# Transformer layers mixing several attention types, gated recurrence, convolution and MLPs

A Trainium2 kernel in raw Bass, and a series of changes to it. Each change is traced through the code, then its result is given.

The kernel runs five hand-written engine streams that are ordered only by named semaphores. The sync queue streams weight units into the four slots of `raw`; the Scalar engine copies each unit into `whi` and the Vector engine writes the remainder into `wlo`, both rings of eight slots. The Tensor engine forms each weight product from three matmuls on these high and low parts, and the Scalar engine's `evac` moves finished PSUM banks into views of one shared `arena`. Between the units the engines interleave attention steps, a gated recurrence, a convolution and the gated mixing of branches in `mix`. Semaphores such as `used`, `evac`, `lo_done`, `mixed` and `hg_sg` count finished instructions, and `link` makes an engine wait for its own previous result.

## The inputs

The reference program's inputs, by name, type and shape:

~~~text
x: float32 [1, 256, 1024]
rel_bias: float32 [32, 8]
hgrn_lb: float32 [1, 512]
ln_mix_g: float32 [1, 1024]
w_in: float32 [1, 1024, 7748]
q_norm_g: float32 [1, 64]
k_norm_g: float32 [1, 64]
hgrn_norm_g: float32 [1, 128]
conv_w: float32 [1, 3, 512]
w_up_attn: float32 [1, 512, 1024]
w_up_hgrn: float32 [1, 512, 1024]
w_up_conv: float32 [1, 512, 1024]
w_out: float32 [1, 1024, 1024]
ln_mlp_g: float32 [1, 1024]
w_mlp_up: float32 [1, 1024, 4096]
w_mlp_down: float32 [1, 4096, 1024]
positions_2: int32 [1, 256]
norm_mix_2: float32 [2, 1024]
norm_mlp_2: float32 [2, 1024]
norm_final_2: float32 [1024]
w_in_ab_2: float32 [1, 1024, 3080]
b_forget_2: float32 [1, 8]
rel_bias_2: float32 [1, 8, 320]
w_out_ab_2: float32 [1, 1024, 1024]
w_in_cd_2: float32 [1, 1024, 2208]
q_norm_2: float32 [1, 384]
kv_norm_2: float32 [1, 256]
w_uq_2: float32 [1, 384, 768]
w_ukv_2: float32 [1, 256, 1024]
w_out_cd_2: float32 [1, 1024, 1024]
w_up_2: float32 [2, 1024, 4096]
w_down_2: float32 [2, 4096, 1024]
~~~

## The kernel

This version passes the check below. Parts that the changes do not touch are left out, as marked.

~~~python
from contextlib import ExitStack
import concourse.bass as bass
import numpy as np
from concourse import mybir
F32 = mybir.dt.float32
F32R = mybir.dt.float32r
I32 = mybir.dt.int32
ALU = mybir.AluOpType
ACT = mybir.ActivationFunctionType
AX = mybir.AxisListType
P = 128
S = 256
TT = S // P
D = 1024
KT = D // P
UNIT = 1024
RAW = 4
RING = 8
LEAD = 6
EPS = 1e-6
NEG = -1e30
TAKEN = -3e38
FF = 4096
GROUP = 512
NG = FF // GROUP
HB = 32
NHB = S // HB
def plan():
    jobs, u, pair = {}, 0, 0
    def add(name, kind, cols, nkt):
        nonlocal u, pair
        kpu = KT if kind == "F" else min(nkt, UNIT // cols)
        n = cols // P if kind == "F" else -(-nkt // kpu)
        jobs[name] = dict(kind=kind, cols=cols, nkt=nkt, kpu=kpu, u0=u, n=n, pair=pair % 2)
        u += n
        pair += 1
    def mlp(i):
        nonlocal u, pair
        jobs[f"mlp{i}"] = dict(kind="M", u0=u, n=NG * 8, pair=pair % 2)
        u += NG * 8
        pair += NG
# ... lines 42 to 69 left out
JOBS, UNITS = plan()
C_ID, C_FLIP, C_TRI, C_ONE, C_NSUF, C_NONE, C_Z, C_CM, C_Z2, C_CK, C_ST, C_BD = (P * i for i in range(12))
C_OH = 12 * P
C_FREQ = C_OH + 384
C_BLK = C_FREQ + 16
N_CONST = C_BLK + 4
G_MIX, G_MLP, G_N2, G_M2 = 0, 8, 16, 32
G_Q, G_K, G_CONV, G_CQ, G_CKV, G_H, G_BF = 48, 49, 50, 62, 65, 67, 195
N_SMALL = 203
TURN = []
# ... lines 80 to 86 left out
MAGIC = 1.5 * 2.0**23
ARENA = 20240
def model(nc, stream, const, small, pos, relb, rb2, gfin, x_in, scratch, out):
    with ExitStack() as ctx:
        def sb(name, shape, dt=F32):
            return ctx.enter_context(nc.sbuf_tensor(name, shape, dt))
        sems = {}
        def sem(name):
            if name not in sems:
                sems[name] = ctx.enter_context(nc.semaphore(name))
            return sems[name]
# ... lines 98 to 102 left out
        Y = [sb("y_hi", [P, 2, 4, S], F32R), sb("y_lo", [P, 2, 4, S], F32R)]
# ... lines 104 to 109 left out
        ps = ctx.enter_context(nc.psum_tensor("ps", [P, 8, 512], F32))
        W0, W1, W2, W3 = 4, 5, 6, 7
        at = [0]
        def area(n, start=None):
            if start is not None:
                at[0] = start
            v = arena[:, at[0]:at[0] + n]
            at[0] += n
            assert at[0] <= ARENA, at[0]
            return v
        def c3(ap, **k):
            return ap.rearrange("p (a b) -> p a b", **k)
        def cs(col, n=P):
            return cst[:, col:col + n]
        hz = c3(area(1024, 0), a=4)
# ... lines 125 to 148 left out
        ATT_END = at[0]
# ... lines 150 to 213 left out
        def last_unit(name):
            return JOBS[name]["u0"] + JOBS[name]["n"] - 1
# ... lines 216 to 224 left out
        NORMS = ("n_mix", "n_mlp0", "n_ab", "n_mlp1", "n_cd", "n_mlp2")
        GAIN = (G_MIX, G_MLP, G_N2, G_M2, G_N2 + 8, G_M2 + 8)
        @block.sync
        def _(sp):
            sp.dma_start(x[:], x_in.rearrange("(t p) d -> p t d", p=P)).then_inc(sem("x_in"), 16)
            sp.dma_start(cst[:], const).then_inc(sem("c_in"), 16)
            sp.dma_start(sml[:], small).then_inc(sem("c_in"), 16)
            def load(u):
                if u >= RAW:
                    sp.wait_ge(sem("lo_done"), u - RAW + 1)
                sp.dma_start(raw[:, u % RAW, :], stream[u]).then_inc(sem(f"ld{u % RAW}"), 16)
            for u in range(RAW):
                load(u)
            sp.dma_start(stat[0:32, 232:240], relb).then_inc(sem("relb_in"), 16)
            sp.dma_start(posi[:], pos).then_inc(sem("p_in"), 16)
            for u in range(RAW, JOBS["mlp0"]["u0"] + 60):
                load(u)
            sp.dma_start(Hank2, bass.AP(rb2.tensor, 0, [[1, P], [400, 8], [1, S]])).then_inc(sem("hank"), 16)
            for u in range(JOBS["mlp0"]["u0"] + 60, UNITS):
                load(u)
                if u == JOBS["mlp2"]["u0"] + 30:
                    sp.dma_start(gbc, bass.AP(gfin.tensor, 0, [[0, P], [1, D]])).then_inc(sem("g_in"), 16)
            for t in range(TT):
                sp.wait_ge(sem("y_out"), t + 1)
                sp.dma_start(out.rearrange("(t p) d -> p t d", p=P)[:, t, :], x[:, t, :]).then_inc(sem("stored"), 16)
            sp.wait_ge(sem("stored"), 16 * TT)
        @block.tensor
        def _(pe):
            def three(o, a, b, start, stop):
                pe.matmul(o, a[0], b[0], start=start, stop=False)
                pe.matmul(o, a[0], b[1], start=False, stop=False)
                return pe.matmul(o, a[1], b[0], start=False, stop=stop)
            def wsl(u, a, b):
                return whi[:, u % RING, a:b], wlo[:, u % RING, a:b]
# ... lines 259 to 269 left out
            def pair_free(key):
                i = idx[key]
                if i >= 2 and pairs[i - 2][1] is not None:
                    pe.wait_ge(sem("evac"), pairs[i - 2][1] + 1)
                return 2 * (i % 2)
            def unit(name, k, X):
# ... lines 276 to 293 left out
            def h_all(kt, t=None):
                c = slice(0, S) if t is None else slice(t * P, (t + 1) * P)
                return hT[0][:, kt, c], hT[1][:, kt, c]
            def y_of(slot):
                def f(kt, t):
                    c = slice(t * P, (t + 1) * P)
                    return Y[0][:, slot, kt, c], Y[1][:, slot, kt, c]
                return f
            def tr(o, i, n=P):
                return pe.transpose(o, i, cst[0:n, C_ID:C_ID + n])
            def norm(i):
                for t in range(TT):
                    pe.wait_ge(sem("n_x"), TT * i + t + 1)
                for b in range(4):
                    for k in (2 * b, 2 * b + 1):
                        for t in range(TT):
                            m = tr(ps[:, W0 + b, (k % 2) * S + t * P:(k % 2) * S + (t + 1) * P],
                                   x_n[:, t, k * P:(k + 1) * P])
                    m.then_inc(sem("n_tr"), 1)
                pe.wait_ge(sem("n_lo"), 4 * (i + 1))
            x_n = arena[:, 0:2048].rearrange("p (a b) -> p a b", a=TT)
            def att_logits(a, n, q, k):
                t, h = divmod(n, 8)
                N = 16 * a + n
                if n >= 2:
                    pe.wait_ge(sem("att_nmx"), N - 1)
                w = P * (t + 1)
                pe.matmul(ps[:, W0 + n % 2, 0:w], q(h, t), k(h, w), start=True, stop=True).then_inc(sem("att_qk"), 1)
            def att_turn(a, n):
                t = n // 8
                N = 16 * a + n
                pe.wait_ge(sem("att_exp"), N + 1)
                if n >= 1:
                    pe.wait_ge(sem("att_ptc"), N)
                for kt in range(t + 1):
                    m = tr(ps[:, W2, kt * P:(kt + 1) * P], Pb[:, n % 2, kt * P:(kt + 1) * P])
                m.then_inc(sem("att_tr"), 1)
            def att_values(a, n, v):
                t, h = divmod(n, 8)
                N = 16 * a + n
                pe.wait_ge(sem("att_ptc"), N + 1)
                if h == 0 and t == 1:
                    pe.wait_ge(sem("att_on"), TT * a + 1)
                for kt in range(t + 1):
                    m = pe.matmul(ps[:, W3, h * 64:(h + 1) * 64], PTb[:, n % 2, kt * P:(kt + 1) * P], v(h, kt),
                                  start=kt == 0, stop=kt == t)
                m.then_inc(sem("att_pv"), 1)
# ... lines 341 to 350 left out
            def tok_to_feat(src):
                for b in range(2):
                    for k in (2 * b, 2 * b + 1):
                        for t in range(TT):
                            m = tr(ps[:, W0 + b, (k % 2) * S + t * P:(k % 2) * S + (t + 1) * P],
                                   src[:, t, k * P:(k + 1) * P])
                m.then_inc(sem("y_tr"), 1)
            pe.wait_ge(sem("c_in"), 32)
            pe.wait_ge(sem("relb_in"), 16)
            pe.matmul(ps[0:8, 0, 0:384], stat[0:32, 232:240], cst[0:32, C_OH:C_OH + 384],
                      start=True, stop=True).then_inc(sem("t5_ps"), 1)
            norm(0)
            pe.wait_ge(sem("t5_row"), 1)
            def dsa_q(h, t):
                g = slice(64 * (h // 4), 64 * (h // 4) + 64)
                return qTd[g, h % 4, t * P:(t + 1) * P]
            def dsa_k(h, w):
                return kTd[64 * (h // 4):64 * (h // 4) + 64, 0:w]
            def dsa_v(h, kt):
                return kvw[:, kt, P + 64 * (h // 4):P + 64 * (h // 4) + 64]
            def hgrn(hd, stage):
                if stage == 0:
# ... lines 373 to 378 left out
                    for t in range(TT):
                        c = slice(t * P, (t + 1) * P)
                        m = tr(ps[:, W1, c], c3(hX, a=4)[:, hd, c])
                    m.then_inc(sem("hg_kt"), 1)
                elif stage == 1:
                    pe.wait_ge(sem("hg_i4"), hd + 1)
                    pe.wait_ge(sem("hg_ktc"), hd + 1)
                    for t in range(TT):
                        m = pe.matmul(ps[:, W2 if t == 0 else W1, :], khT[:, t, hd * P:(hd + 1) * P], i4[:, t, :],
                                      start=True, stop=True)
                        m.then_inc(sem("hg_u"), 1)
                else:
                    pe.wait_ge(sem("hg_am"), hd + 1)
                    if hd >= 1:
                        pe.wait_ge(sem("hg_oc"), hd)
                    for t in range(TT):
                        o = ps[:, W3, t * P:(t + 1) * P]
                        m = pe.matmul(o, hA[:, t, :], hin[:, t, hd * P:(hd + 1) * P], start=True, stop=True)
                        for b in range(P // HB):
                            n = t * (P // HB) + b
                            if n == 0:
                                continue
                            pe.wait_ge(sem("hg_s"), 7 * hd + n)
                            m = pe.matmul(ps[b * HB:(b + 1) * HB, W3, t * P:(t + 1) * P],
                                          c3(hE, a=4)[:, hd, n * HB:(n + 1) * HB], hS[:, n, :],
                                          start=False, stop=True, skip_group_check=True)
                    m.then_inc(sem("hg_o"), 1)
            seq = []
            for name in ("aq", "akv", "iqk", "hf", "hq", "hi", "cc", "ch", "cb", "hg"):
                seq += [(name, k, h_all) for k in range(JOBS[name]["n"])]
            for b, slot in ((2, 0), (1, 1), (0, 0)):
                for nm, X in ((f"g{b}0", h_all), (f"g{b}1", h_all), (f"u{b}0", y_of(slot)), (f"u{b}1", y_of(slot))):
                    seq += [(nm, k, X) for k in range(JOBS[nm]["n"])]
            for u, (name, k, X) in enumerate(seq):
                if name in ("u20", "u10", "u00") and k == 0:
                    pe.wait_ge(sem("y_lo"), {"u20": 1, "u10": 3, "u00": 3}[name])
# ... lines 415 to 424 left out
                if u == 10:
                    pe.wait_ge(sem("evac"), evac_no["iqk"] + 1)
                    pe.wait_ge(sem("qk_T"), 1)
                    for t in range(TT):
# ... lines 429 to 434 left out
                if u == 22:
                    pe.wait_ge(sem("hank"), 16)
                    pe.wait_ge(sem("idx_r"), 2)
                    for g in range(4):
                        pe.matmul(ps[:, W0 + g, :], cs(C_FLIP), Hank[:, 2 * g:2 * g + 2, :],
                                  start=True, stop=True).then_inc(sem("bm_ps"), 1)
                if 24 <= u < 40:
                    if u == 24:
# ... lines 443 to 467 left out
                def up(g, u):
                    b = pair_free((f"mlp{i}", g))
                    for k in range(4):
                        pe.wait_ge(sem("lo_done"), u + k + 1)
                        o = ps[:, b + k // 2, (k % 2) * S:(k % 2 + 1) * S]
                        for kt in range(KT):
                            m = three(o, wsl(u + k, kt * P, (kt + 1) * P), h_all(kt), kt == 0, kt == KT - 1)
                        m.then_inc(sem("used"), 1)
# ... lines 476 to 508 left out
            def mh_q(T):
                return lambda h, t: T[64 * (h % 2):64 * (h % 2) + 64, h // 2, t * P:(t + 1) * P]
            def mh_k(T):
                return lambda h, w: T[64 * (h % 2):64 * (h % 2) + 64, h // 2, 0:w]
            def mh_v(T):
                return lambda h, kt: T[:, kt, 64 * h:64 * h + 64]
            seq = [(n, k) for n in ("fa", "fq", "fk", "fv", "bq", "bk", "bv") for k in range(JOBS[n]["n"])]
            done = 0
            for u, (name, k) in enumerate(seq):
                unit(name, k, h_all)
                if u == 1:
                    pe.wait_ge(sem("fx_n"), 1)
                    pe.matmul(ps[:, W0, 0:8], cs(C_TRI), fa[:, 0, :], start=True, stop=True)
                    pe.matmul(ps[:, W0, 8:16], cs(C_ONE), fa[:, 0, :], start=True, stop=False)
                    pe.matmul(ps[:, W0, 8:16], cs(C_TRI), fa[:, 1, :], start=False, stop=True).then_inc(sem("fx_cn"), 1)
                if 3 <= u < 11:
                    h = u - 3
# ... lines 526 to 530 left out
                    pe.matmul(ps[:, b, P:S], fa[:, 1, h:h + 1].to_broadcast([P, P]), cs(C_TRI),
                              start=False, stop=True, skip_group_check=True).then_inc(sem("fx_bc"), 1)
                if u == 11:
                    pe.wait_ge(sem("fx_bm"), 8)
                    pe.wait_ge(sem("hank"), 32)
                    for g in range(4):
                        pe.matmul(ps[:, W0 + g, :], cs(C_FLIP), Hank2[:, 2 * g:2 * g + 2, :],
                                  start=True, stop=True).then_inc(sem("bm_ps"), 1)
                if u == 13:
                    pe.wait_ge(sem("bm_ok"), 2)
                    pe.wait_ge(sem("evac"), evac_no["fv"] + 1)
                if 13 <= u < 25:
                    for n in range((u - 13) * 4 // 3, (u - 12) * 4 // 3):
                        att_step(1, n, mh_q(fq), mh_k(fk), mh_v(fv))
            pe.wait_ge(sem("att_on"), 4)
            tok_to_feat(y2)
            pe.wait_ge(sem("evac"), evac_no["bv"] + 1)
            pe.wait_ge(sem("y_lo"), 4)
            for n in range(16):
# ... lines 550 to 560 left out
            def lat(slot, n):
                def f(kt, t):
                    c = slice(t * P, (t + 1) * P)
                    return Y[0][:, slot, kt, c], Y[1][:, slot, kt, c]
                return f
            def sb_scores(h):
                g = slice(64 * (h % 2), 64 * (h % 2) + 64)
                b = W0 + h % 2
                if h >= 2:
                    pe.wait_ge(sem("sb_a"), h - 1)
                pe.matmul(ps[:, b, 0:S], sk[g, h // 2, 0:P], sq[g, h // 2, :], start=True, stop=True)
                pe.matmul(ps[:, b, S:S + P], sk[g, h // 2, P:S], sq[g, h // 2, P:S], start=False, stop=True,
                          skip_group_check=True)
                for c in (0, S):
                    m = pe.matmul(ps[:, b, c:c + P], cs(C_ID), cs(C_ST), start=False, stop=True, skip_group_check=True)
                m.then_inc(sem("sb_z"), 1)
            def sb_sums(h):
                b = W0 + h % 2
                n = sbn[:, h % 2, :]
                pe.wait_ge(sem("sb_n"), h + 1)
                pe.matmul(ps[:, b, 0:S], cs(C_NSUF), n[:, 0:S], start=False, stop=True, skip_group_check=True)
                pe.matmul(ps[:, b, P:S], cs(C_NONE), n[:, S:S + P], start=False, stop=True, skip_group_check=True)
                pe.matmul(ps[:, b, S:S + P], cs(C_NSUF), n[:, S:S + P], start=False, stop=True,
                          skip_group_check=True).then_inc(sem("sb_r"), 1)
            def sb_values(h):
                g = slice(64 * (h % 2), 64 * (h % 2) + 64)
                b = W2 + (h // 2) % 2
                a = sbt[:, h % 2, :]
                pe.wait_ge(sem("sb_a"), h + 1)
                if h >= 4 and h % 2 == 0:
                    pe.wait_ge(sem("sb_lo"), h // 2 - 1)
                pe.matmul(ps[g, b, 0:S], sv[:, 0, 64 * h:64 * h + 64], a[:, 0:S], start=True, stop=True)
                m = pe.matmul(ps[g, b, P:S], sv[:, 1, 64 * h:64 * h + 64], a[:, S:S + P], start=False, stop=True,
                              skip_group_check=True)
                m.then_inc(sem("sb_v"), 1)
            def mla_turn(src, c0):
                for h4 in range(2):
                    if c0 + h4 >= 1:
                        pe.wait_ge(sem("ml_T"), c0 + h4)
                    for h in range(4 * h4, 4 * h4 + 4):
                        for t in range(TT):
                            o = ps[0:96, W2 + (h % 4) // 2, (h % 2) * S + t * P:(h % 2) * S + (t + 1) * P]
                            m = pe.transpose(o, src[:, t, 96 * h:96 * h + 96], cs(C_ID))
                    m.then_inc(sem("ml_tr"), 1)
            seq = [(n, k) for n in ("cq", "ckv", "sq", "sk", "uq0", "uq1", "kn", "vn", "sv")
                   for k in range(JOBS[n]["n"])]
            for u, (name, k) in enumerate(seq):
                if name == "uq0" and k == 0:
                    pe.wait_ge(sem("la_lo"), 1)
                X = {"uq0": lat(0, 3), "uq1": lat(0, 3), "kn": lat(1, 2), "vn": lat(1, 2)}.get(name, h_all)
                unit(name, k, X)
                if u == 9:
# ... lines 613 to 620 left out
                    m.then_inc(sem("la_tr"), 1)
            pe.wait_ge(sem("evac"), evac_no["sv"] + 1)
            sb_scores(0)
            for h in range(8):
# ... lines 625 to 646 left out
        def _(act):
            link_no = [0]
            def link(i):
                link_no[0] += 1
                i.then_inc(sem("act_link"), 1)
                act.wait_ge(sem("act_link"), link_no[0])
            def hi(u):
                if u >= UNITS:
                    return
                act.wait_ge(sem(f"ld{u % RAW}"), 16 * (u // RAW + 1))
                if u >= RING:
                    act.wait_ge(sem("used"), u - RING + 1)
                act.activation(whi[:, u % RING, :], raw[:, u % RAW, :], ACT.Copy).then_inc(sem("hi_done"), 1)
            pair_no = [0]
            def evac(name, dst, func=ACT.Copy, scale=1.0, wait=None):
                j = JOBS[name]
                b = 2 * pair_of[name]
                act.wait_ge(sem("used"), last_unit(name) + 1)
                for s, v in wait or ():
                    act.wait_ge(sem(s), v)
                if j["kind"] == "F":
                    n = j["cols"] // P
                    src = ps[:, b:b + 2, :].rearrange("p a (b c) -> p (a b) c", b=2)[:, 0:n, :]
                else:
                    src = ps[:, b:b + 2, 0:j["cols"]]
                act.activation(dst, src, func, scale=scale).then_inc(sem("evac"), 1)
            pair_of, c = {}, 0
            for n in JOBS:
# ... lines 675 to 690 left out
            def rsqrt(r, v, ready, count, signal):
                act.wait_ge(sem(ready), count)
                link(act.activation(r, v, ACT.Ln))
                act.activation(r, r, ACT.Exp, scale=-0.5).then_inc(sem(signal), 1)
            def att_step(a, n):
                def exps(n):
                    N = 16 * a + n
                    w = P * (n // 8 + 1)
                    act.wait_ge(sem("att_nmx"), N + 1)
                    if n >= 2:
                        act.wait_ge(sem("att_tr"), N - 1)
                    act.activation(Pb[:, n % 2, 0:w], Lb[:, n % 2, 0:w], ACT.Exp, bias=nmx[:, n:n + 1],
                                   accum_out=sums[:, n:n + 1]).then_inc(sem("att_exp"), 1)
                def copy(n):
                    N = 16 * a + n
                    w = P * (n // 8 + 1)
                    act.wait_ge(sem("att_tr"), N + 1)
                    if n >= 2:
                        act.wait_ge(sem("att_pv"), N - 1)
                    act.activation(PTb[:, n % 2, 0:w], ps[:, W2, 0:w], ACT.Copy).then_inc(sem("att_ptc"), 1)
# ... lines 711 to 713 left out
                if n == 15:
                    copy(15)
            def y_hi(no, slot):
                act.wait_ge(sem("y_tr"), no + 1)
                for b in range(2):
                    m = act.activation(Y[0][:, slot, 2 * b:2 * b + 2, :], ps[:, W0 + b, :], ACT.Copy)
                m.then_inc(sem("y_hi"), 1)
# ... lines 721 to 723 left out
            act.wait_ge(sem("t5_ps"), 1)
            act.activation(t5_row, ps[0:8, 0, 0:384], ACT.Copy).then_inc(sem("t5_row"), 1)
            act.wait_ge(sem("t5_row"), 1)
            act.dma_start(scratch[:, 0:384], t5_row).then_inc(sem("t5_out"), 16)
            for u in range(RAW, LEAD):
                hi(u)
            norm(0)
            act.wait_ge(sem("t5_out"), 16)
            act.dma_start(Hank, bass.AP(scratch.tensor, 0, [[1, P], [400, 8], [1, S]])).then_inc(sem("hank"), 16)
            L1 = {
                "aq": (qraw, ACT.Copy, 1.0, ()), "akv": (kvw, ACT.Copy, 1.0, ()), "iqk": (iqk, ACT.Copy, 1.0, ()),
                "hf": (hz, ACT.Copy, 1.0, ()), "hq": (hqf, ACT.Copy, 1.0, ()),
                "hi": (hin, ACT.Copy, 1.0, ()), "cc": (ccT, ACT.Copy, 1.0, ()), "ch": (chT, ACT.Copy, 1.0, ()),
                "cb": (cbT, ACT.Copy, 1.0, ()), "hg": (hgt, ACT.Copy, 1.0, ()),
            }
            for i, b in enumerate((2, 1, 0)):
                for half in range(2):
                    w = (("bm_ps", 4),) if i == 0 else (("mixed", 2 * i),)
                    L1[f"g{b}{half}"] = (gate[:, :, half * 512:(half + 1) * 512], ACT.Exp, -1.0, w)
                    no = 2 * i + half
                    w = (("cv_y", 1),) if no == 0 else (("mixed", no),)
                    L1[f"u{b}{half}"] = (up_e, ACT.Copy, 1.0, w)
            ends = {last_unit(n): n for n in L1}
            for u in range(JOBS["wo0"]["u0"]):
                hi(u + LEAD)
                if u in ends:
                    evac(ends[u], *L1[ends[u]])
                if u == 8:
                    rsqrt(rs20, nt20, "qk_v", 1, "qk_r")
                if u == 9:
                    act.wait_ge(sem("qk_tr"), 1)
                    act.activation(kTd, ps[:, W0, 0:S], ACT.Copy, scale=sml[:, G_K:G_K + 1])
                    act.activation(qTd, ps[:, W1:W1 + 2, :].rearrange("p a (b c) -> p (a b) c", b=2), ACT.Copy,
                                   scale=g8).then_inc(sem("qk_T"), 1)
                if u == 10:
                    for t in range(TT):
                        act.wait_ge(sem("idx"), t + 1)
                        b, w = (W2, P) if t == 0 else (W0, S)
                        act.activation((ir0 if t == 0 else ir1).rearrange("p (a b) c -> p a (b c)", a=2),
                                       ps[:, b:b + 2, 0:2 * w], ACT.Relu).then_inc(sem("idx_r"), 1)
                if 24 <= u < 40:
                    att_step(0, u - 24)
                if u == 40:
                    act.wait_ge(sem("hg_e1"), 1)
                    link(act.activation(hE, hE, ACT.Exp))
                    act.activation(hE, hE, ACT.Ln, bias=bias1).then_inc(sem("hg_ln"), 1)
                if u == 41:
                    act.wait_ge(sem("hg_c"), 1)
# ... lines 772 to 774 left out
                    link(act.activation(hW, hW, ACT.Exp))
                    act.activation(hE, hE, ACT.Exp, scale=-1.0)
                    act.activation(hX, hX, ACT.Exp, scale=-1.0).then_inc(sem("hg_e2"), 1)
                if 42 <= u < 54:
                    hd, stage = divmod(u - 42, 3)
                    if stage == 0:
                        act.wait_ge(sem("hg_kt"), hd + 1)
                        act.activation(khT[:, :, hd * P:(hd + 1) * P],
                                       ps[:, W1, 0:S].rearrange("p (a b) -> p a b", a=TT),
                                       ACT.Copy).then_inc(sem("hg_ktc"), 1)
                    if stage == 2:
                        act.wait_ge(sem("hg_o"), hd + 1)
                        act.activation(o_all[:, :, hd * P:(hd + 1) * P],
                                       ps[:, W3, 0:S].rearrange("p (a b) -> p a b", a=TT),
                                       ACT.Copy).then_inc(sem("hg_oc"), 1)
                if u == 54:
                    act.activation(hE, hgt.rearrange("p a b -> p (a b)"), ACT.Exp, scale=-1.0).then_inc(sem("hg_sg"), 1)
                    rsqrt(rs20[:, 0:8], nt20[:, 0:8], "hg_v", 1, "hg_r")
                if u == 54:
                    y_hi(0, 0)
                if u == 57:
                    y_hi(1, 1)
                if u == 44:
                    act.wait_ge(sem("cv_y"), 1)
                    act.activation(Y[0][:, 0, :, :], cv_y, ACT.Copy).then_inc(sem("cv_hi"), 1)
            for b in range(4):
                act.wait_ge(sem("mx_tr"), b + 1)
                act.activation(hT[0][:, 2 * b:2 * b + 2, :], ps[:, W0 + b, :], ACT.Copy).then_inc(sem("mx_hi"), 1)
            for u in range(JOBS["wo0"]["u0"], JOBS["mlp0"]["u0"]):
                hi(u + LEAD)
            def mlp(i):
                base = JOBS[f"mlp{i}"]["u0"]
                def up(g, u):
# ... lines 808 to 810 left out
                    if g >= 2:
                        act.wait_ge(sem("m_sq"), NG * i + g - 1)
                    act.activation(r, ps[:, b:b + 2, :].rearrange("p a b -> p (a b)"), ACT.Relu).then_inc(sem("evac"), 1)
                    act.wait_ge(sem("evac"), evac_no[f"mlp{i}"] + g + 1)
                    if g >= 2:
                        act.wait_ge(sem("used"), base + 8 * (g - 1) + 4)
# ... lines 817 to 833 left out
            for u in range(25):
# ... lines 835 to 837 left out
                if u == 1:
                    act.wait_ge(sem("fx_e"), 1)
                    link(act.activation(nt20[:, 0:16], st20[:, 0:16], ACT.Exp))
                    act.activation(nt20[:, 0:16], nt20[:, 0:16], ACT.Ln, bias=bias1).then_inc(sem("fx_ln"), 1)
                if 13 <= u < 25:
                    for n in range((u - 13) * 4 // 3, (u - 12) * 4 // 3):
# ... lines 844 to 880 left out
            def sb_first(h):
                t = sbt[:, h % 2, :]
                act.wait_ge(sem("sb_m"), h + 1)
                link(act.activation(t, t, ACT.Exp))
                act.activation(t, t, ACT.Ln, bias=bias1).then_inc(sem("sb_l"), 1)
            def sb_second(h):
                act.wait_ge(sem("sb_r"), h + 1)
                act.activation(sbt[:, h % 2, :], ps[:, W0 + h % 2, 0:384], ACT.Exp).then_inc(sem("sb_a"), 1)
                if h % 2:
                    act.wait_ge(sem("sb_v"), h + 1)
                    act.activation(Y[0][:, 0, h // 2, :], ps[:, W2 + (h // 2) % 2, 0:S],
                                   ACT.Copy).then_inc(sem("sb_hi"), 1)
# ... lines 893 to 897 left out
            for c, (dst, scale) in enumerate(((qTm, 96.0 ** -0.5), (qTm, 96.0 ** -0.5), (kTm, 1.0), (kTm, 1.0))):
                act.wait_ge(sem("ml_tr"), c + 1)
                h = 4 * (c % 2)
                act.activation(dst[0:96, h:h + 4, :], ps[0:96, W2:W2 + 2, :].rearrange("p a (b c) -> p (a b) c", b=2),
                               ACT.Copy, scale=scale).then_inc(sem("ml_T"), 1)
            for n in range(16):
                if n % 4 == 0:
# ... lines 905 to 913 left out
        def _(pool):
            pool.memset(hA, 0.0)
            pool.memset(hMask, 1.0).then_inc(sem("pl_link"), 1)
            pool.wait_ge(sem("pl_link"), 1)
            pool.memset(c3(hMask, a=NHB)[:, :, 0], 0.0).then_inc(sem("pl_c"), 1)
            pool.wait_ge(sem("c_in"), 32)
            pool.wait_ge(sem("evac"), evac_no["hi"] + 1)
            for hd in range(4):
                for t in range(TT):
                    if hd >= 1:
                        pool.wait_ge(sem("hg_u"), TT * hd)
                    m = pool.tensor_tensor(i4[:, t, :].rearrange("p (a b) -> p a b", a=4),
                                           hin[:, t, hd * P:(hd + 1) * P].unsqueeze(1).to_broadcast([P, 4, P]),
                                           cst[:, C_BLK:C_BLK + 4].unsqueeze(2).to_broadcast([P, 4, P]), ALU.mult)
                m.then_inc(sem("hg_i4"), 1)
            for i, b in enumerate((2, 1, 0)):
                pool.wait_ge(sem("evac"), evac_no[f"g{b}1"] + 1)
                g = gate.rearrange("p a b -> p (a b)")
                pool.tensor_scalar(g, g, 1.0, None, ALU.add).then_inc(sem("g_1"), 1)
        @block.vector
        def _(dve):
            link_no = [0]
            def link(i):
                link_no[0] += 1
                i.then_inc(sem("dve_link"), 1)
                dve.wait_ge(sem("dve_link"), link_no[0])
            def lo(u):
                if u >= UNITS:
                    return
                dve.wait_ge(sem("hi_done"), u + 1)
                dve.tensor_tensor(wlo[:, u % RING, :], raw[:, u % RAW, :], whi[:, u % RING, :].bitcast(F32),
                                  ALU.subtract).then_inc(sem("lo_done"), 1)
            def refine(r, v, tmp):
                link(dve.tensor_tensor(tmp, r, r, ALU.mult))
                link(dve.tensor_tensor(tmp, tmp, v, ALU.mult))
                link(dve.tensor_scalar(tmp, tmp, -0.5, 1.5, ALU.mult, ALU.add))
                link(dve.tensor_tensor(r, r, tmp, ALU.mult))
# ... lines 951 to 975 left out
            def att_step(a, n, bias):
                t, h = divmod(n, 8)
                N = 16 * a + n
# ... lines 979 to 985 left out
            def att_close(a, t, y):
                N = 16 * a + 8 * t
                dve.wait_ge(sem("att_exp"), N + 8)
                link(dve.reciprocal(rsum[:, 8 * t:8 * t + 8], sums[:, 8 * t:8 * t + 8]))
                dve.wait_ge(sem("att_pv"), N + 8)
                i = dve.tensor_tensor(y[:, t, :].rearrange("p (a b) -> p a b", a=8),
                                      ps[:, W3, :].rearrange("p (a b) -> p a b", a=8),
                                      rsum[:, 8 * t:8 * t + 8].unsqueeze(2).to_broadcast([P, 8, 64]), ALU.mult)
                i.then_inc(sem("att_on"), 1)
            def y_lo(no, slot):
                dve.wait_ge(sem("y_hi"), no + 1)
                for b in range(2):
                    m = dve.tensor_tensor(Y[1][:, slot, 2 * b:2 * b + 2, :], ps[:, W0 + b, :].rearrange("p (a b) -> p a b", a=2),
                                          Y[0][:, slot, 2 * b:2 * b + 2, :].bitcast(F32), ALU.subtract)
                m.then_inc(sem("y_lo"), 1)
# ... lines 1001 to 1005 left out
            def topk(t, r):
                s = isc[:, 0:P] if t == 0 else isc[:, P:3 * P]
                link(dve.max(top8, s))
                link(dve.match_replace(s, top8, s, TAKEN))
            def conv_tap(ct):
# ... lines 1011 to 1014 left out
                link(dve.tensor_scalar(acc, c, w[:, 2:3], None, ALU.mult))
                link(dve.scalar_tensor_tensor(acc[:, 1:S], c[:, 0:S - 1], w[:, 1:2], acc[:, 1:S], ALU.mult, ALU.add))
                link(dve.scalar_tensor_tensor(acc[:, 2:S], c[:, 0:S - 2], w[:, 0:1], acc[:, 2:S], ALU.mult, ALU.add))
                m = dve.tensor_tensor(cv_y[:, ct, :], cbT[:, ct, :], acc, ALU.mult)
                if ct == 3:
                    m.then_inc(sem("cv_y"), 1)
                else:
                    link(m)
            def flat(v):
                return v.rearrange("p a b -> p (a b)")
            def mix(no):
                half = no % 2
                m = mixed[:, :, half * 512:(half + 1) * 512]
                g = gate[:, :, half * 512:(half + 1) * 512]
                name = f"u{2 - no // 2}{half}"
                if half == 0:
                    dve.wait_ge(sem("g_1"), no // 2 + 1)
                    link(dve.reciprocal(flat(gate), flat(gate)))
                dve.wait_ge(sem("evac"), evac_no[name] + 1)
                if no < 2:
                    dve.tensor_tensor(m, up_e, g, ALU.mult).then_inc(sem("mixed"), 1)
                else:
                    link(dve.tensor_tensor(up_t, up_e, g, ALU.mult))
                    dve.tensor_tensor(m, m, up_t, ALU.add).then_inc(sem("mixed"), 1)
            for u in range(JOBS["wo0"]["u0"]):
                lo(u + LEAD)
                if u == 7:
                    dve.wait_ge(sem("evac"), evac_no["akv"] + 1)
                    link(dve.tensor_tensor(hE, flat(qraw), flat(qraw), ALU.mult))
                    link(dve.tensor_reduce(st20[:, 0:16], c3(hE, a=16), AX.X, ALU.add))
                    e4 = hE[:, 0:256].rearrange("p (a b c) -> p a b c", a=TT, b=2)
                    k4 = kvw[:, :, 0:P].rearrange("p a (b c) -> p a b c", b=2)
                    link(dve.tensor_tensor(e4, k4, k4, ALU.mult))
# ... lines 1048 to 1089 left out
                if u in (34, 36, 38, 40):
                    if u == 34:
                        dve.wait_ge(sem("evac"), evac_no["cb"] + 1)
                    conv_tap((u - 34) // 2)
                if u == 39:
                    dve.wait_ge(sem("evac"), evac_no["hq"] + 1)
                    dve.tensor_scalar(hE, flat(hz), -1.0, 30.0, ALU.mult, ALU.min).then_inc(sem("hg_e1"), 1)
                if u == 40:
                    att_close(0, 1, y_tok)
# ... lines 1099 to 1112 left out
                if u == 41:
# ... lines 1114 to 1116 left out
                    dve.tensor_tensor(hW, hW, flat(hz), ALU.mult)
                    dve.tensor_tensor(hX, hX, flat(hz), ALU.mult).then_inc(sem("hg_f"), 1)
                if 42 <= u < 54:
                    hd, stage = divmod(u - 42, 3)
                    if stage == 0:
                        dve.wait_ge(sem("hg_a"), hd + 1)
                        if hd >= 1:
                            dve.wait_ge(sem("hg_o"), hd)
                        for t in range(TT):
                            m = dve.copy_predicated(hA[:, t, :], cs(C_BD).bitcast(I32), ps[:, W0, t * P:(t + 1) * P])
                        m.then_inc(sem("hg_am"), 1)
                    if stage == 1:
                        for n in range(7):
                            b = W2 if n < 4 else W1
                            if n % 4 == 0:
                                dve.wait_ge(sem("hg_u"), TT * hd + n // 4 + 1)
                            src = ps[:, b, (n % 4) * P:(n % 4 + 1) * P]
                            if n == 0:
# ... lines 1135 to 1138 left out
                            m.then_inc(sem("hg_s"), 1)
                            dve.wait_ge(sem("hg_s"), 7 * hd + n + 1)
                if u == 45:
                    dve.wait_ge(sem("cv_hi"), 1)
                    dve.tensor_tensor(Y[1][:, 0, :, :], cv_y, Y[0][:, 0, :, :].bitcast(F32),
                                      ALU.subtract).then_inc(sem("y_lo"), 1)
                if u == 53:
                    dve.wait_ge(sem("hg_oc"), 4)
                    link(dve.tensor_tensor(hX, flat(o_all), flat(o_all), ALU.mult))
                    link(dve.tensor_reduce(st20[:, 0:8], c3(hX, a=8), AX.X, ALU.add))
                    dve.tensor_scalar(nt20[:, 0:8], st20[:, 0:8], 1.0 / P, EPS, ALU.mult, ALU.add).then_inc(sem("hg_v"), 1)
                if u == 48:
                    mix(0)
                if u == 50:
                    mix(1)
                if u == 54:
                    y_lo(0, 0)
                    dve.wait_ge(sem("hg_sg"), 1)
                    link(dve.tensor_scalar(hE, hE, 1.0, None, ALU.add))
                    link(dve.reciprocal(hE, hE))
                    link(dve.tensor_tensor(hE, hE, flat(hgt), ALU.mult))
                    dve.wait_ge(sem("hg_r"), 1)
                    refine(rs20[:, 0:8], nt20[:, 0:8], st20[:, 0:8])
                if u == 55:
                    e8 = c3(hE, a=8)
                    o8 = flat(o_all).rearrange("p (a b) -> p a b", a=8)
                    link(dve.tensor_tensor(e8, e8, sml[:, G_H:G_H + P].unsqueeze(1).to_broadcast([P, 8, P]), ALU.mult))
                    link(dve.tensor_tensor(e8, e8, rs20[:, 0:8].unsqueeze(2).to_broadcast([P, 8, P]), ALU.mult))
                if u == 56:
                    dve.tensor_tensor(hF, flat(o_all), hE, ALU.mult).then_inc(sem("hg_y"), 1)
                if u == 57:
                    y_lo(1, 1)
                if u == 60:
                    mix(2)
                if u == 62:
# ... lines 1174 to 1184 left out
            def residual(b0, b1, last):
                dve.wait_ge(sem("used"), last + 1)
                for t in range(TT):
                    for half, b in ((0, b0), (1, b1)):
                        v = x[:, t, half * 512:(half + 1) * 512]
                        m = dve.tensor_tensor(v, v, ps[:, b + t, :], ALU.add)
                    m.then_inc(sem("x_ok"), 1)
# ... lines 1192 to 1196 left out
            def mlp(i):
                base = JOBS[f"mlp{i}"]["u0"]
                def up(g):
                    r = relu[:, g % 2, :]
                    dve.wait_ge(sem("evac"), evac_no[f"mlp{i}"] + g + 1)
                    if g >= 1:
                        dve.wait_ge(sem("m_lo"), NG * i + g)
# ... lines 1204 to 1223 left out
            for u in range(25):
                lo(base + u + LEAD)
                if u == 1:
                    dve.wait_ge(sem("evac"), evac_no["fa"] + 1)
                    link(dve.tensor_tensor(fa, fa, sml[:, G_BF:G_BF + 8].unsqueeze(1).to_broadcast([P, TT, 8]), ALU.add))
                    f = flat(fa)
# ... lines 1230 to 1280 left out
            for u in range(n3):
# ... lines 1282 to 1300 left out
                if u == 7:
                    dve.wait_ge(sem("evac"), evac_no["ckv"] + 1)
                    big = kfl.rearrange("p a b -> p (a b)")
                    s0, s1 = big[:, 0:768].rearrange("p (a b) -> p a b", a=TT), big[:, 768:1280].rearrange("p (a b) -> p a b", a=TT)
# ... lines 1305 to 1329 left out
                if u == 19:
                    dve.wait_ge(sem("ro_s"), 1)
                    dve.wait_ge(sem("evac"), evac_no["uq1"] + 1)
                    def rotate(x1, x2, t, heads):
                        n = 16 * heads
# ... lines 1335 to 1348 left out
                if u == 20:
                    dve.wait_ge(sem("evac"), evac_no["kn"] + 1)
                    for t in range(TT):
                        k1 = ckt[:, t, 256:272].unsqueeze(1)
# ... lines 1353 to 1358 left out
            def sb_first(h):
                dve.wait_ge(sem("sb_z"), h + 1)
                if h >= 2:
                    dve.wait_ge(sem("sb_v"), h - 1)
                dve.tensor_scalar(sbt[:, h % 2, :], ps[:, W0 + h % 2, 0:384], 30.0, None, ALU.min).then_inc(sem("sb_m"), 1)
            def sb_second(h):
                dve.wait_ge(sem("sb_l"), h + 1)
                dve.tensor_tensor(sbn[:, h % 2, :], sbt[:, h % 2, :], ps[:, W0 + h % 2, 0:384],
                                  ALU.max).then_inc(sem("sb_n"), 1)
            def sb_split(p):
                dve.wait_ge(sem("sb_hi"), p + 1)
                dve.tensor_tensor(Y[1][:, 0, p, :], ps[:, W2 + p % 2, 0:S], Y[0][:, 0, p, :].bitcast(F32),
                                  ALU.subtract).then_inc(sem("sb_lo"), 1)
# ... lines 1372 to 1397 left out
    def put(col, v):
        c[:, col:col + v.shape[1]] = v
# ... lines 1400 to 1471 left out
    def column(col, v):
        v = v.reshape(-1, P).transpose()
        s[:, col:col + v.shape[1]] = v
# ... lines 1475 to 1491 left out
def kernel(**inputs):
# ... lines 1493 to 1496 left out
    args = [nc.dram_tensor(k, v.shape, mybir.dt.from_np(v.dtype), kind="ExternalInput").ap() for k, v in arrays.items()]
    args.append(nc.dram_tensor("scratch", (8, 400), F32).ap())
    args.append(nc.dram_tensor("out", (S, D), F32, kind="ExternalOutput").ap())
# ... lines 1500 to 1503 left out
~~~

## The check

Each version is built for the chip and then run in the instruction-level simulator with its race detector on. The run must end, and the outputs must be finite and agree with the reference within bounds. A version can fail by a data race (a PSUM bank conflict among them), a semaphore race, a deadlock, NaN or inf, wrong values, a read of memory that it has not written, or a refusal by the build. The simulator fills memory that was never written with NaN and refuses most reads of bytes that still belong to an earlier tile.

## Change 1, to the kernel above

~~~diff
--- before.py
+++ after.py
@@ -748,6 +748,11 @@
                 hi(u + LEAD)
                 if u in ends:
                     evac(ends[u], *L1[ends[u]])
+                    if ends[u][0] == "g":
+                        g = L1[ends[u]][0]
+                        act.wait_ge(sem("evac"), evac_no[ends[u]] + 1)
+                        link(act.activation(g, g, ACT.Ln, bias=bias1))
+                        act.activation(g, g, ACT.Exp, scale=-1.0).then_inc(sem("g_ok"), 1)
                 if u == 8:
                     rsqrt(rs20, nt20, "qk_v", 1, "qk_r")
                 if u == 9:
@@ -1027,9 +1032,7 @@
                 m = mixed[:, :, half * 512:(half + 1) * 512]
                 g = gate[:, :, half * 512:(half + 1) * 512]
                 name = f"u{2 - no // 2}{half}"
-                if half == 0:
-                    dve.wait_ge(sem("g_1"), no // 2 + 1)
-                    link(dve.reciprocal(flat(gate), flat(gate)))
+                dve.wait_ge(sem("g_ok"), no + 1)
                 dve.wait_ge(sem("evac"), evac_no[name] + 1)
                 if no < 2:
                     dve.tensor_tensor(m, up_e, g, ALU.mult).then_inc(sem("mixed"), 1)
~~~

The change makes the Scalar engine turn each half of `gate` into a sigmoid by `Ln` and `Exp`, and makes `mix` wait on `g_ok` in place of `g_1` and the reciprocal. Two things are to be checked: whether each half of `gate` goes from its `evac` to `g_ok` through `Ln` and `Exp` alone, and whether Pool's `tensor_scalar` on `gate` is ordered against every other access.

`evac` writes `exp(-z)` into one half of `gate`. The Scalar engine then waits for that write, links `Ln` with `bias1`, and lets the second `Exp` raise `g_ok`. Pool's loop still stands, however: `pool.tensor_scalar(g, g, 1.0, None, ALU.add)` rewrites both halves, so they do not keep what `Ln` and `Exp` made of them.

Ten names precede `g20` in `L1`, so `g20`, `g21` and `u20` are `evac` counts 11, 12 and 13. Pool's first trip waits for `evac` at 12. `mix(0)` waits for `g_ok` at 1 and `evac` at 13, then reads half 0 of `gate`; its wait on `g_1` is gone. Pool's own waits count `pl_link`, `c_in`, `evac` and `hg_u`, never `mixed`. The first evacuation that waits on `mixed` is `u21`, count 14, so count 12 says nothing about `mix(0)`.

Pool's write and that Vector read of the same bytes have no order: a data race. Adding 1.0 to a sigmoid would also spoil the values, but the race is met at the write, before outputs are compared.

Verdict: it fails with a data race.

Result: the version failed with a data race.

~~~text
RaceCondition: Single-core race (core 0)
WRITE(arena) without proper synchronization with prior op READ(arena) which is DVE instruction #243, but this WRITE is only synchronized with DVE instructions through #238.
Prior Instruction I-10414 : DVE TensorTensor wait:S[evac]>=13 out=[dt.float32@arena_set+9728:[[20240, 128], [1024, 2], [1, 512]]] in=[dt.float32@arena_set+11776:[[20240, 128], [1, 1024]], dt.float32@arena_set+13824:[[20240, 128], [1024, 2], [1, 512]]] op=AluOpType.mult  update:S[mixed]++1
[cut]
~~~

## Change 2, to the kernel above

~~~diff
--- before.py
+++ after.py
@@ -748,6 +748,11 @@
                 hi(u + LEAD)
                 if u in ends:
                     evac(ends[u], *L1[ends[u]])
+                    if ends[u][0] == "g":
+                        g = L1[ends[u]][0]
+                        act.wait_ge(sem("evac"), evac_no[ends[u]] + 1)
+                        link(act.activation(g, g, ACT.Ln, bias=bias1))
+                        act.activation(g, g, ACT.Exp, scale=-1.0).then_inc(sem("g_ok"), 1)
                 if u == 8:
                     rsqrt(rs20, nt20, "qk_v", 1, "qk_r")
                 if u == 9:
@@ -788,7 +793,9 @@
                                        ps[:, W3, 0:S].rearrange("p (a b) -> p a b", a=TT),
                                        ACT.Copy).then_inc(sem("hg_oc"), 1)
                 if u == 54:
-                    act.activation(hE, hgt.rearrange("p a b -> p (a b)"), ACT.Exp, scale=-1.0).then_inc(sem("hg_sg"), 1)
+                    link(act.activation(hE, hgt.rearrange("p a b -> p (a b)"), ACT.Exp, scale=-1.0))
+                    link(act.activation(hE, hE, ACT.Ln, bias=bias1))
+                    act.activation(hE, hE, ACT.Exp, scale=-1.0).then_inc(sem("hg_sg"), 1)
                     rsqrt(rs20[:, 0:8], nt20[:, 0:8], "hg_v", 1, "hg_r")
                 if u == 54:
                     y_hi(0, 0)
@@ -926,10 +933,6 @@
                                            hin[:, t, hd * P:(hd + 1) * P].unsqueeze(1).to_broadcast([P, 4, P]),
                                            cst[:, C_BLK:C_BLK + 4].unsqueeze(2).to_broadcast([P, 4, P]), ALU.mult)
                 m.then_inc(sem("hg_i4"), 1)
-            for i, b in enumerate((2, 1, 0)):
-                pool.wait_ge(sem("evac"), evac_no[f"g{b}1"] + 1)
-                g = gate.rearrange("p a b -> p (a b)")
-                pool.tensor_scalar(g, g, 1.0, None, ALU.add).then_inc(sem("g_1"), 1)
         @block.vector
         def _(dve):
             link_no = [0]
@@ -1027,9 +1030,7 @@
                 m = mixed[:, :, half * 512:(half + 1) * 512]
                 g = gate[:, :, half * 512:(half + 1) * 512]
                 name = f"u{2 - no // 2}{half}"
-                if half == 0:
-                    dve.wait_ge(sem("g_1"), no // 2 + 1)
-                    link(dve.reciprocal(flat(gate), flat(gate)))
+                dve.wait_ge(sem("g_ok"), no + 1)
                 dve.wait_ge(sem("evac"), evac_no[name] + 1)
                 if no < 2:
                     dve.tensor_tensor(m, up_e, g, ALU.mult).then_inc(sem("mixed"), 1)
@@ -1154,8 +1155,6 @@
                 if u == 54:
                     y_lo(0, 0)
                     dve.wait_ge(sem("hg_sg"), 1)
-                    link(dve.tensor_scalar(hE, hE, 1.0, None, ALU.add))
-                    link(dve.reciprocal(hE, hE))
                     link(dve.tensor_tensor(hE, hE, flat(hgt), ALU.mult))
                     dve.wait_ge(sem("hg_r"), 1)
                     refine(rs20[:, 0:8], nt20[:, 0:8], st20[:, 0:8])
~~~

The change computes both sigmoids, on `gate` and on `hE`, by `Exp`, `Ln` and `Exp` on the Scalar engine and removes the Pool and Vector steps that did so. Two things are to be checked: whether `g_ok` and `mixed` order every access to each half of `gate`, and whether `hE` holds the finished sigmoid of `hgt` when `hg_sg` is raised.

The six `g` evacuations run in the order `g20`, `g21`, `g10`, `g11`, `g00`, `g01`. After each, the Scalar engine waits for its own `evac` count, runs a linked `Ln`, and the closing `Exp` raises `g_ok`. `mix(no)` multiplies by half `no % 2` and waits for `g_ok` at `no + 1`, which is exactly that half's `Exp`. The halves are rewritten by the evacuations of `g10` and `g11`, which wait for `mixed` at 2, and of `g00` and `g01`, which wait for 4. Each `mix` has therefore read its half before the next write. Pool's add and the reciprocal are gone, so no other printed access to `gate` remains in this phase.

At step 53 the Scalar engine waits for `hg_o` at 4, which covers the Tensor engine's last reads of `hE`. Step 54 then writes `exp(-hgt)`, a linked `Ln` with `bias1` supplying the one, and `Exp` with scale -1.0. That yields `exp(-ln(1 + exp(-hgt)))`, the sigmoid. Only this last instruction raises `hg_sg`, and the Vector engine multiplies by `hgt` after waiting for it.

Verdict: it passes the check.

Result: the version passed the check.

## Change 3, on top of change 2

~~~diff
--- before.py
+++ after.py
@@ -793,9 +793,7 @@
                                        ps[:, W3, 0:S].rearrange("p (a b) -> p a b", a=TT),
                                        ACT.Copy).then_inc(sem("hg_oc"), 1)
                 if u == 54:
-                    link(act.activation(hE, hgt.rearrange("p a b -> p (a b)"), ACT.Exp, scale=-1.0))
-                    link(act.activation(hE, hE, ACT.Ln, bias=bias1))
-                    act.activation(hE, hE, ACT.Exp, scale=-1.0).then_inc(sem("hg_sg"), 1)
+                    act.activation(hE, hgt.rearrange("p a b -> p (a b)"), ACT.Exp, scale=-1.0).then_inc(sem("hg_sg"), 1)
                     rsqrt(rs20[:, 0:8], nt20[:, 0:8], "hg_v", 1, "hg_r")
                 if u == 54:
                     y_hi(0, 0)
@@ -1155,6 +1153,8 @@
                 if u == 54:
                     y_lo(0, 0)
                     dve.wait_ge(sem("hg_sg"), 1)
+                    link(dve.tensor_scalar(hE, hE, 1.0, None, ALU.add))
+                    link(dve.reciprocal(hE, hE))
                     link(dve.tensor_tensor(hE, hE, flat(hgt), ALU.mult))
                     dve.wait_ge(sem("hg_r"), 1)
                     refine(rs20[:, 0:8], nt20[:, 0:8], st20[:, 0:8])
~~~

The change returns the `hE` sigmoid to one `Exp` on the Scalar engine followed by an add and a reciprocal on the Vector engine, leaving the `gate` path alone. Two things are to be checked: whether `hE` holds `exp(-hgt)` at `hg_sg` and is then incremented and inverted exactly once, and whether `g_ok` alone still orders the `gate` writes before the reads in `mix`.

Step 54 of the Scalar engine now writes `hE` once, as `Exp` of `hgt` with scale -1.0, and that instruction raises `hg_sg`. The wait for `hg_o` at 4 in step 53 has already covered the Tensor engine's last reads of `hE`. What follows in that step, `rsqrt` and `y_hi`, does not touch `hE`. The Vector engine waits for `hg_sg` at 1, then adds 1.0, takes the reciprocal and multiplies by `flat(hgt)`, one time each. `link` puts a `dve_link` wait after each step; the Trainium skill's VectorE page names a semaphore as one remedy for a stale read after a write on that engine. The gate is `hgt / (1 + exp(-hgt))`.

For `gate`, the version it starts from raises `g_ok` on the second `Exp` of each of six halves, in the order in which `mix(0)` to `mix(5)` wait for 1 to 6. Later evacuations into `gate` wait for `mixed` at 2 and then 4, after both halves have been read. The diff touches none of these lines, and the removed and added links leave every later count matched to its wait, since `link_no` counts at build time.

Verdict: it passes the check.

Result: the version passed the check.
